# Quadrant-wise matmuls for the HGRN decay-level scores, with PSUM banks 4 to 7 zeroed at kernel start

A Trainium2 kernel in raw Bass, reviewed for correctness before it was run.

## The reference

~~~python
import math
import jax, jax.numpy as jnp
from jax import lax
import numpy as np
D_MODEL = 1024
BATCH = 1
SEQ = 256
DEPTH = 1
CHUNK = 64
D_RNN = 1280
H_RNN = 16
RNN_BLOCK = D_RNN // H_RNN
CONV_A = 4
LRU_C = 8.0
H_ATT = 16
HEAD_DIM = 64
D_ATT = H_ATT * HEAD_DIM
Q_BLOCK = 128
D_FF = 3 * D_MODEL
CONV_F = 3
N_BRANCH = 2
D_IN = 2 * D_RNN + 3 * D_ATT + H_ATT + N_BRANCH * D_MODEL
RMS_EPS = 1e-6
def rms_norm(x, gain):
    xf = x.astype(jnp.float32)
    y = xf * lax.rsqrt(jnp.mean(xf * xf, axis=-1, keepdims=True) + RMS_EPS)
    return (y * gain.astype(jnp.float32)).astype(x.dtype)
def causal_dwconv(x, w, b):
    k_w, c = w.shape
    y = lax.conv_general_dilated(
        x, w[:, None, :].astype(x.dtype), window_strides=(1,), padding=[(k_w - 1, 0)],
        dimension_numbers=("NWC", "WIO", "NWC"), feature_group_count=c)
    return y + b.astype(x.dtype)
def rg_lru(xc, w_a, b_a, w_x, b_x, lam):
    bsz, s, _ = xc.shape
    xb = xc.reshape(bsz, s, H_RNN, RNN_BLOCK)
    r = jax.nn.sigmoid(jnp.einsum("bshi,hij->bshj", xb, w_a).reshape(bsz, s, D_RNN) + b_a)
    i = jax.nn.sigmoid(jnp.einsum("bshi,hij->bshj", xb, w_x).reshape(bsz, s, D_RNN) + b_x)
    log_a = -LRU_C * r.astype(jnp.float32) * jax.nn.softplus(-lam.astype(jnp.float32))
    a = jnp.exp(log_a)
    b_term = jnp.sqrt(-jnp.expm1(2.0 * log_a)) * (i * xc).astype(jnp.float32)
    def combine(left, right):
        a1, h1 = left
        a2, h2 = right
        return a1 * a2, a2 * h1 + h2
    _, h = lax.associative_scan(combine, (a, b_term), axis=1)
    return h.astype(xc.dtype)
def forgetting_attention(q, k, v, f_logit):
    bsz, s, _ = q.shape
    q = q.reshape(bsz, s, H_ATT, HEAD_DIM).transpose(0, 2, 1, 3)
    k = k.reshape(bsz, s, H_ATT, HEAD_DIM).transpose(0, 2, 1, 3)
    v = v.reshape(bsz, s, H_ATT, HEAD_DIM).transpose(0, 2, 1, 3)
    cum = jnp.cumsum(jax.nn.log_sigmoid(f_logit.astype(jnp.float32)), axis=1).transpose(0, 2, 1)
    scale = 1.0 / math.sqrt(HEAD_DIM)
    outs = []
    for blk in range(s // Q_BLOCK):
        qs, qe = blk * Q_BLOCK, (blk + 1) * Q_BLOCK
        sc = jnp.einsum("bhqd,bhkd->bhqk", q[:, :, qs:qe], k[:, :, :qe]).astype(jnp.float32) * scale
        sc = sc + cum[:, :, qs:qe, None] - cum[:, :, None, :qe]
        allowed = jnp.arange(qe)[None, :] <= jnp.arange(qs, qe)[:, None]
        sc = jnp.where(allowed, sc, -jnp.inf)
        p = jax.nn.softmax(sc, axis=-1).astype(v.dtype)
        outs.append(jnp.einsum("bhqk,bhkd->bhqd", p, v[:, :, :qe]))
    o = jnp.concatenate(outs, axis=2)
    return o.transpose(0, 2, 1, 3).reshape(bsz, s, D_ATT)
def first_inputs(seed: int = 0) -> dict:
    key = jax.random.key(seed)
    ks = jax.random.split(key, 24)
    f32 = jnp.float32
    nrm = lambda k, shape, fan_in: jax.random.normal(k, shape, f32) * (fan_in ** -0.5)
    gain = lambda k: 1.0 + 0.05 * jax.random.normal(k, (DEPTH, D_MODEL), f32)
    small = lambda k, shape: 0.01 * jax.random.normal(k, shape, f32)
    u = jax.random.uniform(ks[9], (DEPTH, D_RNN), f32, 0.9, 0.999)
    a0 = u ** (1.0 / LRU_C)
    lru_lambda = jnp.log(a0) - jnp.log1p(-a0)
    return {
        "x": jax.random.normal(ks[0], (BATCH, SEQ, D_MODEL), f32),
        "mix_norm_pre": gain(ks[1]),
        "mix_norm_post": gain(ks[2]),
        "w_in": nrm(ks[3], (DEPTH, D_MODEL, D_IN), D_MODEL),
        "conv_a_w": nrm(ks[4], (DEPTH, CONV_A, D_RNN), CONV_A),
        "conv_a_b": small(ks[5], (DEPTH, D_RNN)),
        "w_rg_a": nrm(ks[6], (DEPTH, H_RNN, RNN_BLOCK, RNN_BLOCK), RNN_BLOCK),
        "b_rg_a": small(ks[7], (DEPTH, D_RNN)),
        "w_rg_x": nrm(ks[8], (DEPTH, H_RNN, RNN_BLOCK, RNN_BLOCK), RNN_BLOCK),
        "b_rg_x": small(ks[10], (DEPTH, D_RNN)),
        "lru_lambda": lru_lambda,
        "b_forget": jax.random.uniform(ks[11], (DEPTH, H_ATT), f32, 1.0, 4.0),
        "b_merge": small(ks[12], (DEPTH, N_BRANCH, D_MODEL)),
        "w_proj_a": nrm(ks[13], (DEPTH, D_RNN, D_MODEL), D_RNN),
        "w_proj_b": nrm(ks[14], (DEPTH, D_ATT, D_MODEL), D_ATT),
        "w_out": nrm(ks[15], (DEPTH, D_MODEL, D_MODEL), D_MODEL),
        "ffn_norm_pre": gain(ks[16]),
        "ffn_norm_post": gain(ks[17]),
        "w_up": nrm(ks[18], (DEPTH, D_MODEL, 2 * D_FF), D_MODEL),
        "conv_f_w": nrm(ks[19], (DEPTH, CONV_F, 2 * D_FF), CONV_F),
        "conv_f_b": small(ks[20], (DEPTH, 2 * D_FF)),
        "w_down": nrm(ks[21], (DEPTH, D_FF, D_MODEL), D_FF),
    }
def first_block(x, mix_norm_pre, mix_norm_post, w_in, conv_a_w, conv_a_b, w_rg_a, b_rg_a,
              w_rg_x, b_rg_x, lru_lambda, b_forget, b_merge, w_proj_a, w_proj_b, w_out,
              ffn_norm_pre, ffn_norm_post, w_up, conv_f_w, conv_f_b, w_down):
    offs = np.cumsum([D_RNN, D_RNN, D_ATT, D_ATT, D_ATT, H_ATT, D_MODEL]).tolist()
    for layer in range(DEPTH):
        h = rms_norm(x, mix_norm_pre[layer])
        proj = jnp.einsum("bsd,de->bse", h, w_in[layer])
        xa, ga, q, k, v, f_logit, g_a, g_b = jnp.split(proj, offs, axis=-1)
        xc = causal_dwconv(xa, conv_a_w[layer], conv_a_b[layer])
        hr = rg_lru(xc, w_rg_a[layer], b_rg_a[layer], w_rg_x[layer], b_rg_x[layer], lru_lambda[layer])
        y_a = jax.nn.gelu(ga) * hr
        y_b = forgetting_attention(q, k, v, f_logit + b_forget[layer])
        merged = (jax.nn.sigmoid(g_a + b_merge[layer, 0]) * jnp.einsum("bse,ed->bsd", y_a, w_proj_a[layer])
                  + jax.nn.sigmoid(g_b + b_merge[layer, 1]) * jnp.einsum("bse,ed->bsd", y_b, w_proj_b[layer]))
        mix_out = jnp.einsum("bsd,de->bse", merged, w_out[layer])
        x = x + rms_norm(mix_out, mix_norm_post[layer])
        h = rms_norm(x, ffn_norm_pre[layer])
        up = jnp.einsum("bsd,df->bsf", h, w_up[layer])
        up = causal_dwconv(up, conv_f_w[layer], conv_f_b[layer])
        gate, val = jnp.split(up, 2, axis=-1)
        ffn_out = jnp.einsum("bsf,fd->bsd", jax.nn.gelu(gate) * val, w_down[layer])
        x = x + rms_norm(ffn_out, ffn_norm_post[layer])
    return x
DEPTH_2 = 2
N_MIXERS = 2
N_A_LAYERS = (DEPTH_2 + 1) // 2
N_B_LAYERS = DEPTH_2 // 2
HGRN_EXPAND = 128
HGRN_HEADS = D_MODEL // HGRN_EXPAND
HGRN_FDIM = HGRN_HEADS * HGRN_EXPAND
HGRN_IDIM = D_MODEL // HGRN_HEADS
HGRN_CHUNK = 64
ATTN_HEADS = 8
ATTN_HEAD_DIM = D_MODEL // ATTN_HEADS
MOBA_BLOCK = 256
MOBA_TOPK = 3
MOBA_QCHUNK = 32
REL_BUCKETS = 32
REL_MAX_DISTANCE = 1024
D_FF_2 = -(-(8 * D_MODEL) // (3 * 256)) * 256
def rms_norm_2(x, g):
    xf = x.astype(jnp.float32)
    y = xf * lax.rsqrt(jnp.mean(xf * xf, axis=-1, keepdims=True) + RMS_EPS)
    return (y * g.astype(jnp.float32)).astype(x.dtype)
def t5_bucket(dist):
    n = jnp.maximum(dist, 0)
    max_exact = REL_BUCKETS // 2
    nf = jnp.maximum(n, max_exact).astype(jnp.float32)
    large = max_exact + (jnp.log(nf / max_exact) / math.log(REL_MAX_DISTANCE / max_exact)
                         * (REL_BUCKETS - max_exact)).astype(jnp.int32)
    large = jnp.minimum(large, REL_BUCKETS - 1)
    return jnp.where(n < max_exact, n, large)
def hgrn2_mixer(h, w_in, w_out, lb, out_norm):
    b_, s_, _ = h.shape
    f32 = jnp.float32
    proj = h @ w_in
    q, fz, inp, og = jnp.split(proj, [HGRN_FDIM, 2 * HGRN_FDIM, 2 * HGRN_FDIM + D_MODEL], axis=-1)
    q = jax.nn.silu(q.astype(f32))
    lbf = lb.astype(f32)
    f = lbf + (1.0 - lbf) * jax.nn.sigmoid(fz.astype(f32))
    k = 1.0 - f
    logf = jnp.log(f)
    nc = s_ // HGRN_CHUNK
    def to_chunks(t, d):
        return t.reshape(b_, nc, HGRN_CHUNK, HGRN_HEADS, d).transpose(1, 0, 3, 2, 4)
    qc = to_chunks(q, HGRN_EXPAND)
    kc = to_chunks(k, HGRN_EXPAND)
    gc = to_chunks(logf, HGRN_EXPAND)
    ic = to_chunks(inp.astype(f32), HGRN_IDIM)
    causal = jnp.tril(jnp.ones((HGRN_CHUNK, HGRN_CHUNK), dtype=bool))
    def step(state, xs):
        qb, kb, gb, ib = xs
        cum = jnp.cumsum(gb, axis=2)
        diff = cum[:, :, :, None, :] - cum[:, :, None, :, :]
        decay = jnp.exp(jnp.where(causal[:, :, None], diff, -jnp.inf))
        scores = jnp.einsum('bhtn,bhsn,bhtsn->bhts', qb, kb, decay)
        o = (jnp.einsum('bhts,bhsd->bhtd', scores, ib)
             + jnp.einsum('bhtn,bhnd->bhtd', qb * jnp.exp(cum), state))
        last = cum[:, :, -1:, :]
        state = (state * jnp.exp(last[:, :, 0, :, None])
                 + jnp.einsum('bhsn,bhsd->bhnd', kb * jnp.exp(last - cum), ib))
        return state, o
    s0 = jnp.zeros((b_, HGRN_HEADS, HGRN_EXPAND, HGRN_IDIM), f32)
    _, o = lax.scan(step, s0, (qc, kc, gc, ic))
    o = o.transpose(1, 0, 3, 2, 4).reshape(b_, s_, D_MODEL)
    o = rms_norm_2(o, out_norm) * jax.nn.sigmoid(og.astype(f32))
    return (o.astype(h.dtype) @ w_out).astype(h.dtype)
def moba_mixer(h, w_in, w_out, rel_table):
    b_, s_, _ = h.shape
    f32 = jnp.float32
    nh, dh = ATTN_HEADS, ATTN_HEAD_DIM
    q, k, v = jnp.split(h @ w_in, 3, axis=-1)
    heads = lambda t: t.reshape(b_, s_, nh, dh).transpose(0, 2, 1, 3)
    q, k, v = heads(q), heads(k), heads(v)
    nb = -(-s_ // MOBA_BLOCK)
    pad = nb * MOBA_BLOCK - s_
    kp = jnp.pad(k, ((0, 0), (0, 0), (0, pad), (0, 0)))
    vp = jnp.pad(v, ((0, 0), (0, 0), (0, pad), (0, 0)))
    kb = kp.reshape(b_, nh, nb, MOBA_BLOCK, dh)
    vb = vp.reshape(b_, nh, nb, MOBA_BLOCK, dh)
    kmean = jnp.mean(kb.astype(f32), axis=3)
    scale = dh ** -0.5
    nqc = s_ // MOBA_QCHUNK
    qch = q.reshape(b_, nh, nqc, MOBA_QCHUNK, dh).transpose(2, 0, 1, 3, 4)
    bi = jnp.arange(b_)[:, None, None, None]
    hi = jnp.arange(nh)[None, :, None, None]
    table_t = rel_table.T
    topk = min(MOBA_TOPK, nb)
    kk = topk * MOBA_BLOCK
    def chunk(args):
        c, qb = args
        q0 = c * MOBA_QCHUNK
        qpos = q0 + jnp.arange(MOBA_QCHUNK)
        j = q0 // MOBA_BLOCK
        gate = jnp.einsum('bhqd,bhnd->bhqn', qb.astype(f32), kmean)
        gate = jnp.where(jnp.arange(nb) < j, gate, -jnp.inf)
        _, sel = lax.top_k(gate, topk)
        sel_ok = jnp.arange(topk) < j
        ks = kb[bi, hi, sel]
        vs = vb[bi, hi, sel]
        s_sel = jnp.einsum('bhqd,bhqkpd->bhqkp', qb, ks).astype(f32) * scale
        kpos_sel = sel[..., None] * MOBA_BLOCK + jnp.arange(MOBA_BLOCK)
        bias_sel = table_t[hi[..., None], t5_bucket(qpos[:, None, None] - kpos_sel)]
        s_sel = jnp.where(sel_ok[:, None], s_sel + bias_sel.astype(f32), -jnp.inf)
        kown = lax.dynamic_slice_in_dim(kp, j * MOBA_BLOCK, MOBA_BLOCK, axis=2)
        vown = lax.dynamic_slice_in_dim(vp, j * MOBA_BLOCK, MOBA_BLOCK, axis=2)
        dist_own = qpos[:, None] - (j * MOBA_BLOCK + jnp.arange(MOBA_BLOCK))[None, :]
        bias_own = rel_table[t5_bucket(dist_own)].transpose(2, 0, 1).astype(f32)
        s_own = jnp.einsum('bhqd,bhpd->bhqp', qb, kown).astype(f32) * scale + bias_own
        s_own = jnp.where(dist_own >= 0, s_own, -jnp.inf)
        logits = jnp.concatenate([s_sel.reshape(b_, nh, MOBA_QCHUNK, kk), s_own], axis=-1)
        p = jax.nn.softmax(logits, axis=-1).astype(vb.dtype)
        p_sel = p[..., :kk].reshape(b_, nh, MOBA_QCHUNK, topk, MOBA_BLOCK)
        p_own = p[..., kk:]
        return (jnp.einsum('bhqkp,bhqkpd->bhqd', p_sel, vs)
                + jnp.einsum('bhqp,bhpd->bhqd', p_own, vown))
    o = lax.map(chunk, (jnp.arange(nqc), qch))
    o = o.transpose(1, 0, 3, 2, 4).reshape(b_, s_, D_MODEL)
    return (o @ w_out).astype(h.dtype)
def swiglu(h, w13, w2):
    g, u = jnp.split(h @ w13, 2, axis=-1)
    return ((jax.nn.silu(g) * u) @ w2).astype(h.dtype)
def second_inputs(seed: int = 0) -> dict:
    key = jax.random.key(seed)
    ks = jax.random.split(key, 14)
    nrm = lambda k, shape, fan_in: jax.random.normal(k, shape, jnp.float32) * (fan_in ** -0.5)
    gain = lambda k, shape: 1.0 + 0.02 * jax.random.normal(k, shape, jnp.float32)
    return {
        "x": jax.random.normal(ks[0], (BATCH, SEQ, D_MODEL), jnp.float32),
        "norm_mix": gain(ks[1], (DEPTH_2, D_MODEL)),
        "norm_ffn": gain(ks[2], (DEPTH_2, D_MODEL)),
        "hgrn_w_in": nrm(ks[3], (N_A_LAYERS, D_MODEL, 2 * HGRN_FDIM + 2 * D_MODEL), D_MODEL),
        "hgrn_lb_logits": 1.0 + 0.1 * jax.random.normal(ks[4], (N_A_LAYERS + 1, HGRN_FDIM), jnp.float32),
        "hgrn_out_norm": gain(ks[5], (N_A_LAYERS, D_MODEL)),
        "hgrn_w_out": nrm(ks[6], (N_A_LAYERS, D_MODEL, D_MODEL), D_MODEL),
        "moba_w_in": nrm(ks[7], (N_B_LAYERS, D_MODEL, 3 * D_MODEL), D_MODEL),
        "moba_w_out": nrm(ks[8], (N_B_LAYERS, D_MODEL, D_MODEL), D_MODEL),
        "rel_bias_table": 0.5 * jax.random.normal(ks[9], (REL_BUCKETS, ATTN_HEADS), jnp.float32),
        "ffn_w13": nrm(ks[10], (DEPTH_2, D_MODEL, 2 * D_FF_2), D_MODEL),
        "ffn_w2": nrm(ks[11], (DEPTH_2, D_FF_2, D_MODEL), D_FF_2),
        "final_norm": gain(ks[12], (D_MODEL,)),
    }
def second_block(x, norm_mix, norm_ffn, hgrn_w_in, hgrn_lb_logits, hgrn_out_norm, hgrn_w_out,
              moba_w_in, moba_w_out, rel_bias_table, ffn_w13, ffn_w2, final_norm):
    lb_all = jnp.cumsum(jax.nn.softmax(hgrn_lb_logits.astype(jnp.float32), axis=0), axis=0)[:N_A_LAYERS]
    h = x
    for layer in range(DEPTH_2):
        y = rms_norm_2(h, norm_mix[layer])
        idx = layer // N_MIXERS
        if layer % N_MIXERS == 0:
            y = hgrn2_mixer(y, hgrn_w_in[idx], hgrn_w_out[idx], lb_all[idx], hgrn_out_norm[idx])
        else:
            y = moba_mixer(y, moba_w_in[idx], moba_w_out[idx], rel_bias_table)
        h = h + y
        h = h + swiglu(rms_norm_2(h, norm_ffn[layer]), ffn_w13[layer], ffn_w2[layer])
    return rms_norm_2(h, final_norm)
def setup_inputs(seed=0):
    out = dict(first_inputs(seed))
    for name, value in second_inputs(seed + 1).items():
        if name != "x":
            out[name + "_2"] = value
    return out
def reference(
    x, mix_norm_pre, mix_norm_post, w_in, conv_a_w, conv_a_b, w_rg_a, b_rg_a, w_rg_x, b_rg_x,
    lru_lambda, b_forget, b_merge, w_proj_a, w_proj_b, w_out, ffn_norm_pre, ffn_norm_post, w_up,
    conv_f_w, conv_f_b, w_down, norm_mix_2, norm_ffn_2, hgrn_w_in_2, hgrn_lb_logits_2,
    hgrn_out_norm_2, hgrn_w_out_2, moba_w_in_2, moba_w_out_2, rel_bias_table_2, ffn_w13_2,
    ffn_w2_2, final_norm_2,
):
    x = first_block(
        x, mix_norm_pre, mix_norm_post, w_in, conv_a_w, conv_a_b, w_rg_a, b_rg_a, w_rg_x,
        b_rg_x, lru_lambda, b_forget, b_merge, w_proj_a, w_proj_b, w_out, ffn_norm_pre,
        ffn_norm_post, w_up, conv_f_w, conv_f_b, w_down,
    )
    return second_block(
        x, norm_mix_2, norm_ffn_2, hgrn_w_in_2, hgrn_lb_logits_2, hgrn_out_norm_2, hgrn_w_out_2,
        moba_w_in_2, moba_w_out_2, rel_bias_table_2, ffn_w13_2, ffn_w2_2, final_norm_2,
    )
_drawn_inputs = setup_inputs
def setup_inputs(seed=0):
    import zlib
    import numpy as np
    out = dict(_drawn_inputs(seed))
    spreads = {}
    factors = {'b_rg_a': 8.0,
     'b_rg_x': 8.0,
     'b_merge': 8.0,
     'conv_f_b': 5.976,
     'norm_mix_2': 6.742,
     'norm_ffn_2': 4.567,
     'hgrn_lb_logits_2': 8.0,
     'hgrn_out_norm_2': 8.0,
     'final_norm_2': 2.832}
    for name, (base, spread) in spreads.items():
        noise = np.random.default_rng([zlib.crc32(name.encode()), seed]).standard_normal(out[name].shape)
        drawn = base * np.exp(spread * noise) if base else spread * noise
        out[name] = __import__('jax').numpy.asarray(drawn.astype(out[name].dtype))
    for name, factor in factors.items():
        out[name] = (out[name] * factor).astype(out[name].dtype)
    return out
~~~

## The kernel before

This version passed the check below.

Parts that the change does not touch are left out, as marked.

~~~python
from contextlib import ExitStack
import concourse.bass as bass
from concourse import mybir
F32 = mybir.dt.float32
F32R = mybir.dt.float32r
I32 = mybir.dt.int32
ACT = mybir.ActivationFunctionType
ALU = mybir.AluOpType
AX = mybir.AxisListType
P = 128
S = 256
D = 1024
C = D // P
D_RNN = 1280
R = D_RNN // P
RNN_BLOCK = 80
H_FOX, DH_FOX = 16, 64
H_MOBA, DH_MOBA = 8, 128
BUCKETS = 32
F1 = 3 * D // P
F2 = 2816 // P
EPS = 1e-6
LRU_C = 8.0
NEG = -1.0e30
TINY = 1.0e-18
BLK = 8
RING = 4
BANKS = 4
HI_AHEAD, LO_AHEAD = 4, 3
PHASES = [("xa", R, R), ("v", C, C), ("gates", 8, 0), ("ga", R, R), ("qk", 2 * C, 2 * C), ("sa", C, C), ("sb", C, C),
# ... lines 31 to 34 left out
PART, TILE = {}, {}
# ... lines 36 to 39 left out
PARTS, TILES = _p, _t
GATE_IN = [[0, 1], [0, 1, 2], [1, 2, 3], [2, 3, 4], [3, 4]]
GATE_PARTS = [[0, 1, 2], [3, 4]]
COLS, NCOL = {}, 0
# ... lines 44 to 49 left out
EXT = 3 * P
LEVELS, TAKEN = 8, 6
UNITS = 82
def build(nc, stream, par_d, x_d, wf_d, table_d, onehot_d, ident_d, mask_d, lmask_d, out_d):
    scr = nc.dram_tensor("bias_rows", [H_MOBA, P, EXT], F32, kind="Internal")
    row = nc.dram_tensor("bias_row", [H_MOBA, EXT], F32, kind="Internal")
    with ExitStack() as ctx:
        def sb(name, shape, dt=F32):
            return ctx.enter_context(nc.sbuf_tensor(name, shape, dt))
        def sem(name):
            return ctx.enter_context(nc.semaphore(name))
# ... lines 61 to 65 left out
        F = sb("work", [P, UNITS, S])
# ... lines 67 to 77 left out
        bank = [ctx.enter_context(nc.psum_tensor(f"bank{i}", [P, 512], F32)) for i in range(8)]
# ... lines 79 to 82 left out
        X = F[:, 52:60, :]
        RSTD = F[:, 81, :]
        SQT, ACC, SQL = F[:, 24, :], F[:, 25, :], F[:, 26, :]
        M = F[:, 12:20, :]
        SQ, HT = F[:, 60:68, :], F[:, 32:40, :]
# ... lines 88 to 90 left out
        XA, GA, XC = F[:, 0:10, :], F[:, 0:10, :], F[:, 10:20, :]
        QZ = [F[:, 20:28, :], F[:, 52:60, :]]
        KZ, V = [F[:, 28:36, :], F[:, 44:52, :]], F[:, 36:44, :]
        WF_HI, WF_LO = (u[:, 2 * R + 2, 0:C * H_FOX] for u in (u_hi, u_lo))
        CUM_ROW = [KZ[0][DH_FOX:DH_FOX + 1, :, :], KZ[1][0:1, :, :]]
        SGA, SGB = F[:, 44:52, :], F[:, 52:60, :]
        RG, IG, ASQ = F[:, 60:70, :], F[:, 70:80, :], att_pt[:, :, 0:S]
        PRA, PRB = F[:, 70:78, :], F[:, 0:8, :]
        LOW = F[:, 27:31, :]
        UB, YB, GB, PB, GR = F[:, 0:4, :], F[:, 4:8, :], F[:, 8:10, :], F[:, 10:12, :], F[:, 0:2, :]
        FG, CUM, KK, QS = F[:, 0:8, :], F[:, 8:16, :], F[:, 16:24, :], F[:, 24:32, :]
        INP, OG = F[:, 32:40, :], F[:, 40:48, :]
        LM = flat(F[:, 48:51, :]).bitcast(I32).rearrange("p (l z j) -> p l z j", l=TAKEN, z=2)
        EB = [F[:, 0:8, :], F[:, 60:68, :]]
        PD = F[:, 68:76, :]
        PX = F[:, 76:80, :].rearrange("p u (z t) -> p (u z) t", z=2)
        ONES_ROW = F[:, 80, :]
        OH = F[:, 16:24, :]
        CK, LK = KK, OG
        def toks(ap):
            return flat(ap).rearrange("p (z c t) -> p z c t", z=2, c=C)
        U_CUM, U_KK, U_CK, U_QS, U_PD, U_EB = 8, 16, 16, 24, 68, (0, 60)
# ... lines 113 to 129 left out
        H_REV, RSTD_REV = u_two[:, 2 * C:3 * C, :, 0:P], F[:, 51, 0:P]
        h_turned, rstd_turned = sem("h_turned"), sem("rstd_turned")
        FG_T, CUM_T, KK_T, CK_T, QS_T, PD_T = (toks(x) for x in (FG, CUM, KK, CK, QS, PD))
        EB_T = [toks(x) for x in EB]
        MQ, MK, MV = F[:, 0:8, :], F[:, 8:16, :], F[:, 32:40, :]
        BIAS = flat(F[:, 68:80, :]).rearrange("p (h e) -> p h e", h=H_MOBA)
# ... lines 136 to 141 left out
        RCOL = der[:, 64:66]
        D_TINY = 66
# ... lines 144 to 198 left out
        NORMS = {n: i for i, n in enumerate(["mix", "post", "ffn", "post2", "n0", "o", "f0", "n1", "f1", "final"])}
        X_SRC = {"ffn": (x_ready, 0), "n0": (x_ready, C), "f0": (x_ready, 2 * C), "n1": (evacuated, TILE["down1"]),
                 "f1": (evacuated, TILE["mo"]), "final": (evacuated, TILE["down2"])}
        PAIR_SUMS = ["mix", "ffn", "n0"]
        POOL_SUMS = ["post", "post2", "o", "f0", "n1", "f1", "final"]
        LAST_BY_ACT = ["post", "post2", "final"]
        NEXT = {"mix": "mix_pre", "ffn": "ffn_pre", "n0": "norm_mix", "f0": "norm_ffn", "n1": "norm_mix",
                "f1": "norm_ffn"}
        GAIN0 = {"mix": 0, "ffn": 0, "n0": 0, "f0": 0, "n1": C, "f1": C}
        SCANS = {}
# ... lines 209 to 214 left out
        HALVES = {"up1": 0, "up2": 2 * F2}
        H_COUNT = {n: 8 * i for i, n in enumerate(["mix", "ffn", "n0", "f0", "n1", "f1"])}
        @block.sync
        def _(sp):
            sp.dma_start(par[:, :], par_d).then_inc(par_in, 16)
            for n in range(RING):
                if n < 2:
                    half = slice(n * C // 2, (n + 1) * C // 2)
                    sp.dma_start(X[:, half, :], x_d[:, half, :]).then_inc(x_in[n], 16)
                sp.dma_start(raw[:, n, :], stream[n]).then_inc(landed[n], 16)
# ... lines 225 to 236 left out
        def _(act):
            A = nc.scalar.activation
# ... lines 239 to 467 left out
            def level_decay(l):
                if l == LEVELS:
                    act.wait_ge(arg_ready, 2 * (l - 2) + 1)
                    A(EB_T[0][:, 0, :, :], EB_T[0][:, 0, :, :], ACT.Exp)
# ... lines 472 to 475 left out
            def take_wide(l):
                b = 2 ** l
                h = b // 2
                for g in range(2):
# ... lines 480 to 482 left out
                    for z in range(2):
                        for n in range(P // b):
                            rows = slice(n * b + z * h, n * b + z * h + h)
                            cols = slice(n * b + (1 - z) * h, n * b + (1 - z) * h + h)
                            last = A(PD_T[rows, z, 4 * g:4 * g + 4, cols], src[rows, z, :, n * h:(n + 1) * h], ACT.Copy)
                    last.then_inc(lev_sel, 1)
            def gate_tile(t):
# ... lines 490 to 507 left out
            for g in range(2):
                act.wait_ge(lev_mm, 2 * LEVELS + g + 1)
                A(PX[:, 4 * g:4 * g + 4, :], bank[4 + g][:, :].rearrange("p (h t) -> p h t", h=4),
                  ACT.Copy).then_inc(px_copied, 1)
# ... lines 512 to 558 left out
            feed("down1", 3, "n1")
            rms("n1", columns=True)
            act.wait_ge(col_ready, 3)
            for n in range(0, C, 2):
# ... lines 563 to 567 left out
                if s % 2 and s >= 3:
                    exps(H_FOX + (s - 3) // 2)
                multiplied(PART["mqk"] + s)
                hi(0, 0, PART["mqk"] + s + HI_AHEAD)
                if s % 2 == 0 and s >= 4:
                    copy_pt(H_FOX + n - 1)
            head_out(H_FOX + 5, 5)
            copy_pt(H_FOX + 6)
            exps(H_FOX + 7)
            head_out(H_FOX + 6, 6)
            copy_pt(H_FOX + 7)
            head_out(H_FOX + 7, 7)
            feed("mo", 1, "f1")
            rms("f1")
            swiglu("up2")
            for j in range(3 * C):
                multiplied(PART["down2"] + j)
                if j % 3 == 2 and j // 3 < C - 1:
                    low_half(TILE["down2"] + j // 3)
                hi(0, 0, PART["down2"] + j + HI_AHEAD)
                if j == 3 * C - 4:
                    A(touch, touch, ACT.Sqrt)
                if j % 3 == 2:
                    c = j // 3
                    act.wait_ge(evacuated, TILE["down2"] + c + 1)
                    if c == C - 1:
                        A(SQL, X[:, c, :], ACT.Square).then_inc(last_sq, 1)
                    A(HT[:, c, :], X[:, c, :], ACT.Copy, scale=col("final", c)).then_inc(fin_scaled, 1)
            rms("final")
            for c in range(0, C, 2):
                act.wait_ge(ht_ready, len([x for x in range(c + 2) if x % 4 != 3]))
                if c + 1 >= 3:
                    act.wait_ge(ht_pool, (c + 2) // 4)
                act.dma_start(out_d[:, c:c + 2, :], HT[:, c:c + 2, :]).then_inc(out_done, 16)
            act.wait_ge(out_done, 16 * (C // 2))
        @block.vector
        def _(dve):
            v = nc.vector
            chain = Chain(dve, dve_step)
            def lo(i, m, c):
                if isinstance(i, int) and c >= PARTS:
                    return
                slot = c % RING
                dve.wait_ge(hi_ready, lin(i, m, c + 1))
                v.tensor_tensor(w_lo[:, slot, :], raw[:, slot, :], w_hi[:, slot, :].bitcast(F32),
                                ALU.subtract).then_inc(lo_ready, 1)
            def multiplied(c, i=0, m=0):
                dve.wait_ge(part_done, lin(i, m, c + 1))
            def out_of(t):
                return bank[t % BANKS][:, 0:S]
            def step(name, j):
                lo(0, 0, PART[name] + j + LO_AHEAD)
            def columns(n):
                dve.wait_ge(col_mm, n)
                v.tensor_copy(RCOL, bank[4][:, S:S + 2]).then_inc(col_ready, 1)
            def rstd(norm, with_columns=False):
                dve.wait_ge(rms_ready, NORMS[norm] + 1)
                v.reciprocal(RSTD, RSTD).then_inc(rstd_ready, 1)
                if with_columns:
                    dve.wait_ge(col_rms, 1)
                    v.reciprocal(RCOL, RCOL).then_inc(col_ready, 1)
                dve.wait_ge(rstd_ready, NORMS[norm] + 1)
            def h_low(norm, c):
                dve.wait_ge(hh_ready, H_COUNT[norm] + c + 1)
                v.scalar_tensor_tensor(out=h_lo[:, c, :], in0=X[:, c, :], scalar=col(NEXT[norm], GAIN0[norm] + c),
                                       in1=h_hi[:, c, :].bitcast(F32), op0=ALU.mult,
                                       op1=ALU.subtract).then_inc(hl_ready, 1)
            def normed(dst, t):
                v.tensor_tensor(dst, out_of(t), RSTD, ALU.mult).then_inc(evacuated, 1)
            def add_normed(norm, gain, n0, after):
                rstd(norm)
                def scaled(c):
                    if c % 2 == 0:
                        dve.wait_ge(evacuated, TILE["wo" if norm == "post" else "down"] + c + 1)
                        v.tensor_tensor(M[:, c, :], M[:, c, :], RSTD, ALU.mult).then_inc(post_t, 1)
                scaled(0)
                for c in range(C):
                    if c + 1 < C:
                        scaled(c + 1)
                    if c % 2:
                        dve.wait_ge(post_pool, (n0 + c + 1) // 2)
                    else:
                        dve.wait_ge(post_t, (n0 + c) // 2 + 1)
                    v.scalar_tensor_tensor(out=X[:, c, :], in0=M[:, c, :], scalar=col(gain, c), in1=X[:, c, :],
                                           op0=ALU.mult, op1=ALU.add).then_inc(x_ready, 1)
                    if c >= 1:
                        h_low(after, c - 1)
                h_low(after, C - 1)
            v.memset(der[:, D_TINY:D_TINY + 1], TINY)
            v.memset(der[:, D_EPS - 1:D_EPS + 1], EPS).then_inc(der_ready, 1)
            v.memset(ones[:, :], 1.0).then_inc(ones_ready, 1)
            dve.wait_ge(par_in, 16)
            for c in range(C):
                h_low("mix", c)
                if c % 4 == 3:
                    lo(0, 0, c // 4)
            l0, l1 = (par[:, COLS["lb"] + C * r:COLS["lb"] + C * r + C] for r in range(2))
            chain.wait(v.tensor_tensor(der[:, D_LB:D_LB + C], l0, l1, ALU.max))
            for r, l in enumerate((l0, l1)):
                v.tensor_tensor(der[:, D_E + C * r:D_E + C * r + C], l, der[:, D_LB:D_LB + C],
                                ALU.subtract).then_inc(der_ready, 1)
            dve.wait_ge(wf_in, 16)
            v.tensor_copy(WF_HI, wf[:, :]).then_inc(wf_split, 1)
            dve.wait_ge(wf_split, 1)
            v.tensor_tensor(WF_LO, wf[:, :], WF_HI.bitcast(F32), ALU.subtract).then_inc(wf_split, 1)
            lo(0, 0, 2)
            step("xa", 0)
            rstd("mix")
            for p in range(R // 2):
                pair = (2 * p, 2 * p + 1)
                for t in pair:
                    multiplied(PART["xa"] + t)
                    normed(XA[:, t, :], TILE["xa"] + t)
                for t in pair:
                    if t >= 1:
                        step("xa", t)
                if p == 3:
                    columns(1)
                for j in (1, 2, 3):
                    for t in pair:
                        if j == 1:
                            dve.wait_ge(xc_tap, t + 1)
                        else:
                            dve.wait_ge(tap_step, 4 * p + 2 * (j - 2) + t % 2 + 1)
                        ins = v.scalar_tensor_tensor(out=XC[:, t, j:S], in0=XA[:, t, 0:S - j],
                                                     scalar=col("conv_w", (3 - j) * R + t), in1=XC[:, t, j:S],
                                                     op0=ALU.mult, op1=ALU.add)
                        ins.then_inc(taps_done if j == 3 else tap_step, 1)
            def parameters():
                lam = par[:, COLS["lam"]:COLS["lam"] + R]
                dve.wait_ge(sp_ln, 1)
                chain.wait(v.tensor_scalar(der[:, D_NSP:D_NSP + R], lam, -1.0, 0.0, ALU.mult, ALU.max))
                chain.wait(v.tensor_tensor(der[:, D_SP:D_SP + R], der[:, D_SP:D_SP + R], der[:, D_NSP:D_NSP + R],
                                           ALU.add))
                chain.wait(v.tensor_scalar(der[:, D_NSP:D_NSP + R], der[:, D_SP:D_SP + R], -LRU_C, None, ALU.mult))
                v.tensor_scalar(der[:, D_SP:D_SP + R], der[:, D_SP:D_SP + R], LRU_C, None,
                                ALU.mult).then_inc(der_ready, 1)
                dve.wait_ge(lb_exp, 2)
                e0, e1 = (der[:, D_E + C * r:D_E + C * r + C] for r in range(2))
                chain.wait(v.tensor_tensor(e1, e0, e1, ALU.add))
                chain.wait(v.reciprocal(e1, e1))
                chain.wait(v.tensor_tensor(der[:, D_LB:D_LB + C], e0, e1, ALU.mult))
                v.tensor_scalar(der[:, D_1LB:D_1LB + C], der[:, D_LB:D_LB + C], -1.0, 1.0, ALU.mult,
                                ALU.add).then_inc(der_ready, 1)
            def forget_sums():
                dve.wait_ge(f_ln, 1)
                z, az = att_s[0:H_FOX, 0, 0:S], att_s[0:H_FOX, 1, 0:S]
                chain.wait(v.tensor_scalar(z, z, 0.0, None, ALU.min))
                chain.wait(v.tensor_tensor(az, az, z, ALU.subtract))
                chain.wait(v.memset(z, 1.0))
                v.tensor_tensor_scan(ncum[:, :], z, az, 0.0, ALU.mult, ALU.add).then_inc(cum_ready, 1)
            for n in range(C):
                step("v", n)
                if n == 0:
                    dve.wait_ge(f_mm, 1)
                    v.tensor_tensor(att_s[0:H_FOX, 0, 0:S], bank[7][0:H_FOX, 0:S], RSTD[0:H_FOX, :],
                                    ALU.mult).then_inc(f_normed, 1)
            for n in range(8):
                step("gates", n)
                if n == 0:
                    forget_sums()
                if n == 4:
                    parameters()
            def lru_gain(t):
                dve.wait_ge(square_done, t + 1)
                v.scalar_tensor_tensor(out=XC[:, t, :], in0=ASQ[:, t % 2, :], scalar=1.0, in1=XC[:, t, :],
                                       op0=ALU.add, op1=ALU.mult).then_inc(gain_done, 1)
            def lru_scan(t):
                dve.wait_ge(b_done, t + 1)
                v.tensor_tensor_scan(XC[:, t, :], RG[:, t, :], IG[:, t, :], 0.0, ALU.mult,
                                     ALU.add).then_inc(scan_done, 1)
            def lru_lo(t):
                dve.wait_ge(yah, t + 1)
                v.tensor_tensor(u_lo[:, R + t, :], GA[:, t, :], u_hi[:, R + t, :].bitcast(F32),
                                ALU.subtract).then_inc(yal, 1)
            def maxima(n):
                b = n % 2
                dve.wait_ge(s_evac, 2 * n + 2)
                for j, (a, e) in enumerate([(0, P), (P, EXT)]):
                    v.tensor_reduce(stat_s[:, b, j:j + 1], att_s[:, b, a:e], AX.X, ALU.max).then_inc(mx_done, 1)
                dve.wait_ge(mx_done, 2 * n + 2)
                v.tensor_scalar(stat_s[:, b, 2:4], stat_s[:, b, 0:2], -1.0, None, ALU.mult).then_inc(negmax, 1)
# ... lines 750 to 782 left out
            for s in range(4 * C):
# ... lines 784 to 796 left out
                elif s % 2:
                    for o in (0, DH_FOX):
                        rows = slice(o, o + DH_FOX)
                        ins = v.tensor_tensor(KZ[o // DH_FOX][rows, t, :], out_of(TILE["qk"] + s)[rows, :], RSTD[rows, :],
                                              ALU.mult)
                    ins.then_inc(evacuated, 1)
                else:
                    for o in (0, DH_FOX):
                        rows = slice(o, o + DH_FOX)
                        ins = v.scalar_tensor_tensor(out=QZ[o // DH_FOX][rows, t, :], in0=out_of(TILE["qk"] + s)[rows, :],
                                                     scalar=DH_FOX ** -0.5, in1=RSTD[rows, :], op0=ALU.mult,
                                                     op1=ALU.mult)
                    ins.then_inc(evacuated, 1)
# ... lines 810 to 856 left out
            rstd("ffn")
            up_pair(0, 0, first=True)
            up_pair(0, 1)
            with dve.Fori(1, 2 * F1 // 4) as i:
# ... lines 861 to 911 left out
            def level_args(l):
                dve.wait_ge(lev_mm, 2 * (l - 1))
                if l == LEVELS:
                    v.tensor_tensor(EB_T[0][:, 0, :, :], CUM_T[:, 0, :, P - 1:P].to_broadcast([P, C, P]),
                                    CK_T[:, 0, :, :], ALU.subtract).then_inc(arg_ready, 1)
# ... lines 917 to 919 left out
            def level_queries(l):
                dve.wait_ge(dec_ready, l - 1)
                up, q = ((EB_T[0][:, 1, :, :], QS_T[:, 1, :, :]) if l == LEVELS else
                         (packed_queries(U_EB[l % 2], l), later(U_QS, l)))
                v.tensor_tensor(up, up, q, ALU.mult).then_inc(x_up, 1)
# ... lines 925 to 953 left out
            step("hi", 1)
            for l in range(3, LEVELS + 1):
                level_args(l)
                if l - 2 < TAKEN:
# ... lines 958 to 1041 left out
            step("mv", 0)
            rstd("n1", with_columns=True)
            dve.wait_ge(bias_in, 32)
            v.tensor_tensor(BIAS, BIAS, mask[:, :].rearrange("p (o e) -> p o e", o=1).to_broadcast([P, H_MOBA, EXT]),
# ... lines 1046 to 1084 left out
        def _(pool):
# ... lines 1086 to 1146 left out
            def squares(norm, src, count, n0):
                N = C - 1 if norm in LAST_BY_ACT else C
# ... lines 1149 to 1216 left out
        def _(pe):
            mm = nc.tensor.matmul
            def three(t, slot, b, r_two, start, stop, wide=False):
                s = slice(b * P, (b + 1) * P)
                if wide:
                    pair, own = bank[t % BANKS][:, :], bank[t % BANKS][:, 0:S]
# ... lines 1223 to 1226 left out
                    if stop:
                        last = mm(pair, w_hi[:, slot, s], both, start=False, stop=True)
                    return last
                out = bank[t % BANKS][:, 0:S] if isinstance(t, int) else t
# ... lines 1231 to 1250 left out
            def stat(norm, columns=False):
                pe.wait_ge(acc_ready, POOL_SUMS.index(norm) + 1)
                last = mm(bank[4][:, 0:S], ones[:, :], ACC, start=True, stop=norm not in LAST_BY_ACT)
                if norm in LAST_BY_ACT:
                    pe.wait_ge(last_sq, LAST_BY_ACT.index(norm) + 1)
                    last = mm(bank[4][:, 0:S], ones[:, :], SQL, start=False, stop=True)
                if columns:
                    for tok in range(2):
                        last = mm(bank[4][:, S + tok:S + tok + 1], ACC[:, tok * P:(tok + 1) * P], ones[:, 0:1],
                                  start=True, stop=True)
                last.then_inc(stat_done, 1)
            def keep_clock(n):
                for _ in range(n):
                    mm(bank[5][:, S:S + P], ones[:, :], ones[:, :], start=True, stop=True)
            def pair_stat(norm):
                for n, b in ((3, 3), (4, 5), (5, 7)):
# ... lines 1267 to 1269 left out
            def columns(norm):
# ... lines 1271 to 1273 left out
                for tok in range(2):
                    row = RSTD_REV[0:1, :] if tok and norm == "n0" else RSTD[0:1, tok * P:(tok + 1) * P]
                    last = mm(bank[4][:, S + tok:S + tok + 1], row, ones[0:1, 0:1], start=True, stop=True)
                last.then_inc(col_mm, 1)
            def after_norm(norm, name, n, wide=False):
# ... lines 1279 to 1302 left out
            def token_tile(c, t, n, tok, low=None, n0=0, rev=False):
# ... lines 1304 to 1307 left out
                out = bank[(t + n + tok) % BANKS][:, 0:S].rearrange("p (z f) -> p z f", z=2)
                ts = slice(tok * P, (tok + 1) * P)
                for b in range(BLK):
                    if low is not None:
                        pe.wait_ge(low, n0 + b + 1)
                    f = slice(b * P, (b + 1) * P)
                    x_hi, x_lo = (H_REV[:, b, 0, :], H_REV[:, b, 1, :]) if rev else (h_hi[:, b, ts], h_lo[:, b, ts])
                    mm(out, x_hi, w_hi[:, s0:s0 + 2, f], start=(b == 0), stop=False)
# ... lines 1316 to 1336 left out
            pe.wait_ge(tab_in, 32)
            mm(bank[5][0:H_MOBA, 0:EXT], table, onehot, start=True, stop=True).then_inc(ext_mm, 1)
            for t in range(2, R):
                if t == 6:
# ... lines 1341 to 1343 left out
            for c in range(C):
                ws, out = slice(c * H_FOX, (c + 1) * H_FOX), bank[7][0:H_FOX, 0:S]
                mm(out, WF_HI[:, ws], h_hi[:, c, :], start=(c == 0), stop=False)
                mm(out, WF_HI[:, ws], h_lo[:, c, :], start=False, stop=False)
# ... lines 1348 to 1368 left out
            pe.wait_ge(cum_ready, 1)
            for b in range(2):
                last = nc.tensor.transpose(bank[7][:, b * H_FOX:(b + 1) * H_FOX], ncum[:, b * P:(b + 1) * P],
                                           ident[0:H_FOX, 0:H_FOX])
            last.then_inc(cumt_mm, 1)
            tiles(PART["ga"], TILE["ga"], 8)
            for t in range(8, R):
                tile(0, PART["ga"] + t, TILE["ga"] + t)
            def transposes(n):
                b = n % 2
                pe.wait_ge(p_ready, 2 * n + 2)
                if n >= 1:
                    pe.wait_ge(pt_copied, n)
                for j in range(3):
                    ks = slice(j * P, (j + 1) * P)
                    last = nc.tensor.transpose(bank[6][:, ks], att_s[:, b, ks], ident[:, :])
                last.then_inc(pt_mm, 1)
            def fox_scores(h):
                t, out = h // 2, bank[4 + h % 2]
                pe.wait_ge(evacuated, TILE["qk"] + 2 * t + 2)
                if h >= 2:
                    pe.wait_ge(s_evac, 2 * h - 2)
                for a, e, qb in ((0, P, 0), (P, EXT, 1)):
                    last = mm(out[:, a:e], QZ[h % 2][:, t, qb * P:(qb + 1) * P], KZ[h % 2][:, t, 0:e - a], start=True,
                              stop=True)
                last.then_inc(s_mm, 1)
            def values(n, out, vt):
                pe.wait_ge(pt_copied, n + 1)
                pt = att_pt[:, n % 2, :]
                mm(out[:, 0:P], vt(0), pt[:, 0:P], start=True, stop=True)
                mm(out[:, P:S], vt(0), pt[:, P:2 * P], start=True, stop=False)
                mm(out[:, P:S], vt(1), pt[:, 2 * P:EXT], start=False, stop=True).then_inc(pv_mm, 1)
            def fox_values(t):
                pe.wait_ge(pt_copied, 2 * t + 2)
                if t >= 1:
                    pe.wait_ge(y_lo, t)
                def part(q, kb, pk, start, stop):
                    for h in (2 * t, 2 * t + 1):
                        o = h % 2 * DH_FOX
                        vt = flat(V[:, 4 * kb:4 * kb + 4, :])[:, h * DH_FOX:(h + 1) * DH_FOX]
                        last = mm(bank[7][o:o + DH_FOX, q * P:(q + 1) * P], vt, att_pt[:, h % 2, pk * P:(pk + 1) * P],
                                  start=start, stop=stop)
                    return last
                part(0, 0, 0, True, True)
                part(1, 0, 1, True, False)
                part(1, 1, 2, False, True).then_inc(pv_mm, 2)
            pe.wait_ge(gates_evac, 2 * R)
            pe.wait_ge(cumt_ready, 1)
            pe.wait_ge(cum_rows, 32)
            pe.wait_ge(k_zero, 2)
            pe.wait_ge(qz_one, 2)
            for s in range(3 * C):
                tile(0, PART["qk"] + s, TILE["qk"] + s)
                if 0 <= s - 4 < H_FOX:
                    transposes(s - 4)
                if 0 <= s - 2 < H_FOX:
                    fox_scores(s - 2)
                if 0 <= s - 5 < H_FOX and s % 2 == 0:
                    fox_values((s - 6) // 2)
            tiles(PART["sb"], TILE["sb"], C)
            for t in range(C):
                for k in range(R):
                    n, b = divmod(R * t + k, BLK)
                    if b == 0:
                        pe.wait_ge(lo_ready, PART["pa"] + n + 1)
                    if t == 0:
                        pe.wait_ge(yal, k + 1)
                    if k == 0:
                        free_bank(0, 0, TILE["pa"] + t)
                    last = three(TILE["pa"] + t, (PART["pa"] + n) % RING, b, u_two[:, R + k, :, :], k == 0, k == R - 1)
                    if b == BLK - 1:
                        last.then_inc(part_done, 1)
            pe.wait_ge(y_lo, C)
            tiles(PART["pb"], TILE["pb"], C, u_two)
            tile(0, PART["wo"], TILE["wo"], low=ml)
            for t in range(1, C):
                tile(0, PART["wo"] + t, TILE["wo"] + t)
            stat("post")
            keep_clock(20)
            after_norm("ffn", "up", 2 * F1)
            down("down", F1, 0)
            stat("post2")
            keep_clock(20)
            after_norm("n0", "hf", 2 * C)
            columns("n0")
            def pair_mm(l):
                keys, queries = (KK_T, early(U_QS, 1)) if l == 0 else (EB_T[1], later(U_QS, 1))
                for g in range(2):
                    for c in range(4 * g, 4 * g + 4):
                        for z in range(2):
                            o = z * S + c % 4 * (P // 2)
                            last = mm(bank[4 + 2 * l + g][:, o:o + P // 2], keys[:, z, c, :],
                                      queries[:, z, c * (P // 2):(c + 1) * (P // 2), 0], start=True, stop=True)
                    last.then_inc(lev_mm, 1)
            def level_mm(l):
                keys = EB_T[l % 2][:, 0, :, :]
                queries = EB_T[l % 2][:, 1, :, :].rearrange("p c t -> p (c t)").rearrange("p (z c j) -> p z c j", z=2, c=C)
                pe.wait_ge(x_up, l - 1)
                for g in range(2):
                    pe.wait_ge(lev_sel, 2 * (l - 2) + g + 1)
                    out = bank[4 + 2 * (l % 2) + g][:, :].rearrange("p (z c j) -> p z c j", z=2, c=4)
                    for c in range(4 * g, 4 * g + 4):
                        last = mm(out[:, :, c % 4, :], keys[:, c, :], queries[:, :, c, :], start=True, stop=True)
                    last.then_inc(lev_mm, 1)
            def across_mm():
                pe.wait_ge(x_up, LEVELS - 1)
                for g in range(2):
                    pe.wait_ge(lev_sel, 2 * (LEVELS - 2) + g + 1)
                    for j in range(4):
                        c = 4 * g + j
                        last = mm(bank[4 + g][:, j * P:(j + 1) * P], EB_T[0][:, 0, c, :], EB_T[0][:, 1, c, ::-1],
                                  start=True, stop=True)
                    last.then_inc(lev_mm, 1)
            def hi_tile(n, tok):
                token_tile(PART["hi"], TILE["hi"], n, tok, rev=tok == 1)
            def hg_tile(t):
                tile(0, PART["hg"] + t, TILE["hg"] + t)
            hi_tile(0, 0)
            pe.wait_ge(h_turned, C)
            pe.wait_ge(k_ready, C)
            pe.wait_ge(q_ready, C)
            pe.wait_ge(col_ready, 2)
            pair_mm(0)
            hi_tile(0, 1)
            pe.wait_ge(pair_keys, 2)
            pair_mm(1)
            for l in range(2, LEVELS):
                n = 2 * (l - 1)
                for j in range(2):
                    if n < C:
                        hi_tile(n, j)
                    else:
                        hg_tile(n - C + j)
                level_mm(l)
            hg_tile(6)
            across_mm()
            hg_tile(7)
            def head(c):
                out = bank[5 + c % 3]
                if c >= 3:
                    pe.wait_ge(o_sq, c - 2)
                def it(tok):
                    return flat(INP[:, 4 * tok:4 * tok + 4, :])[:, c * P:(c + 1) * P]
                mm(out[:, 0:P], it(0), PD_T[:, 0, c, :], start=True, stop=True)
                mm(out[:, P:S], it(0), PX[:, c, :], start=True, stop=False)
                mm(out[:, P:S], it(1), PD_T[:, 1, c, ::-1], start=False, stop=True).then_inc(o_mm, 1)
            def out_blocks(b):
                for t in range(3):
                    tile(0, PART["ho"] + t, TILE["ho"] + t, u_two, oh_lo, 0, range(b, b + 1))
            pe.wait_ge(lev_sel, 2 * LEVELS)
            pe.wait_ge(px_copied, 2)
            for c in range(C):
                head(c)
                if c >= 2:
                    out_blocks(c - 2)
            out_blocks(C - 2)
            stat("o")
            out_blocks(C - 1)
            for t in range(3, C):
                tile(0, PART["ho"] + t, TILE["ho"] + t, u_two)
            after_norm("f0", "up1", 2 * F2, wide=True)
            down("down1", F2, F1)
            for n in range(0, C, 2):
                for tok in range(2):
                    token_tile(PART["mv"], TILE["mv"], n, tok, hl_ready if n + tok == 0 else None, H_COUNT["n1"])
                    if n + tok == 0:
                        stat("n1", columns=True)
            def moba_scores(h):
                out = bank[4 + h % 2]
                pe.wait_ge(evacuated, TILE["mqk"] + 2 * h + 2)
                pe.wait_ge(s_evac, 2 * (H_FOX + h) - 2)
                mm(out[:, 0:P], MQ[:, h, 0:P], MK[:, h, 0:P], start=True, stop=True)
                mm(out[:, P:EXT], MQ[:, h, P:S], MK[:, h, :], start=True, stop=True).then_inc(s_mm, 1)
            def moba_values(h):
                pe.wait_ge(y_lo, C + h)
                values(H_FOX + h, bank[7][:, 0:S], lambda kb: flat(MV[:, 4 * kb:4 * kb + 4, :])[:, h * P:(h + 1) * P])
            for s in range(2 * C):
                tile(0, PART["mqk"] + s, TILE["mqk"] + s)
                if s % 2 == 0 and s >= 4:
                    transposes(H_FOX + (s - 4) // 2)
                if s % 2 == 0 and s >= 2:
                    moba_scores((s - 2) // 2)
                if s % 2 and s >= 5:
                    moba_values((s - 5) // 2)
            transposes(H_FOX + 6)
            moba_scores(7)
            moba_values(6)
            def first(t, blocks):
                tile(0, PART["mo"] + t, TILE["mo"] + t, u_two, y_lo, C, blocks)
            first(0, range(0, 6))
            first(1, range(0, 3))
            transposes(H_FOX + 7)
            first(1, range(3, 6))
# ... lines 1562 to 1567 left out
            for t in range(3, C):
                tile(0, PART["mo"] + t, TILE["mo"] + t, u_two)
            after_norm("f1", "up2", 2 * F2, wide=True)
            down("down2", F2, F1 + F2)
            stat("final")
# ... lines 1573 to 1581 left out
def kernel(**inputs):
# ... lines 1583 to 1586 left out
    def parts_of(w):
# ... lines 1588 to 1590 left out
        for j in range(per):
            rows = w[j * BLK * P:(j + 1) * BLK * P]
            kb = rows.shape[0] // P
            out[:, j, :, :kb, :] = rows.reshape(kb, P, n // P, P).transpose(2, 1, 0, 3)
        return out.reshape(-1, P, BLK * P)
    def packed(w):
# ... lines 1597 to 1599 left out
    def gate_parts(w):
        out = np.zeros((2, 2, P, BLK, P), np.float32)
        for g in range(2):
            dense = np.zeros((5 * P, 5 * P), np.float32)
            for h in range(8):
                s = slice(h * RNN_BLOCK, (h + 1) * RNN_BLOCK)
                dense[s, s] = w[8 * g + h]
            for n, tiles in enumerate(GATE_PARTS):
# ... lines 1608 to 1661 left out
    aps = [nc.dram_tensor("in_" + n, x.shape, mybir.dt.from_np(x.dtype), kind="ExternalInput").ap()
           for n, x in arrays.items()]
    out = nc.dram_tensor("out", (P, C, S), F32, kind="ExternalOutput").ap()
# ... lines 1665 to 1669 left out
~~~

## The change

Each decay level needs only the score blocks near the diagonal, yet the matmuls computed all 128 key rows against every packed query. The change splits each of these matmuls into four 32-row column tiles. Each tile streams only the queries its key quadrant needs, so the tiles can overlap in the array and stream fewer columns. Parts of the banks are then no longer written at each level, so banks 4 to 7 are set to zero once at the start, and the later selection reads only defined memory.

~~~diff
--- before.py
+++ after.py
@@ -654,9 +654,12 @@
                         h_low(after, c - 1)
                 h_low(after, C - 1)
             v.memset(der[:, D_TINY:D_TINY + 1], TINY)
             v.memset(der[:, D_EPS - 1:D_EPS + 1], EPS).then_inc(der_ready, 1)
+            v.memset(bank[5][:, :], 0.0)
             v.memset(ones[:, :], 1.0).then_inc(ones_ready, 1)
+            for b in (4, 6, 7):
+                v.memset(bank[b][:, :], 0.0)
             dve.wait_ge(par_in, 16)
             for c in range(C):
                 h_low("mix", c)
                 if c % 4 == 3:
@@ -1455,11 +1458,13 @@
                 keys, queries = (KK_T, early(U_QS, 1)) if l == 0 else (EB_T[1], later(U_QS, 1))
                 for g in range(2):
                     for c in range(4 * g, 4 * g + 4):
                         for z in range(2):
-                            o = z * S + c % 4 * (P // 2)
-                            last = mm(bank[4 + 2 * l + g][:, o:o + P // 2], keys[:, z, c, :],
-                                      queries[:, z, c * (P // 2):(c + 1) * (P // 2), 0], start=True, stop=True)
+                            for q in range(4):
+                                o, rows = z * S + c % 4 * (P // 2) + 16 * q, slice(32 * q, 32 * q + 32)
+                                n = c * (P // 2) + 16 * q
+                                last = mm(bank[4 + 2 * l + g][rows, o:o + 16], keys[:, z, c, rows],
+                                          queries[:, z, n:n + 16, 0], start=True, stop=True)
                     last.then_inc(lev_mm, 1)
             def level_mm(l):
                 keys = EB_T[l % 2][:, 0, :, :]
                 queries = EB_T[l % 2][:, 1, :, :].rearrange("p c t -> p (c t)").rearrange("p (z c j) -> p z c j", z=2, c=C)
@@ -1467,9 +1472,16 @@
                 for g in range(2):
                     pe.wait_ge(lev_sel, 2 * (l - 2) + g + 1)
                     out = bank[4 + 2 * (l % 2) + g][:, :].rearrange("p (z c j) -> p z c j", z=2, c=4)
                     for c in range(4 * g, 4 * g + 4):
-                        last = mm(out[:, :, c % 4, :], keys[:, c, :], queries[:, :, c, :], start=True, stop=True)
+                        for q in range(4):
+                            rows = slice(32 * q, 32 * q + 32)
+                            if l == LEVELS - 1:
+                                z, js = slice(q // 2, q // 2 + 1), slice(0, P // 2)
+                            else:
+                                z, js = slice(0, 2), slice(16 * q, 16 * q + 16)
+                            last = mm(out[rows, z, c % 4, js], keys[:, c, rows], queries[:, z, c, js], start=True,
+                                      stop=True)
                     last.then_inc(lev_mm, 1)
             def across_mm():
                 pe.wait_ge(x_up, LEVELS - 1)
                 for g in range(2):
~~~

## The check

The check is the build for the chip, then a run in the instruction-level simulator with its race detector on. The run must end, and the outputs must be finite and agree with the reference within bounds. The ways it can end:

A. it passes
B. a data race: two accesses to the same memory (SBUF, PSUM or DRAM) that nothing orders, a PSUM bank conflict among them
C. a semaphore race: a wait that different increments can meet, or an increment or clear that is not ordered with a wait and can change what the wait sees
D. deadlock or hang: instructions wait on each other for ever, whether the build finds the cycle, the simulator stops, or the run times out
E. NaN or inf turns up in an output or on the way
F. wrong values: finite, but they differ from the reference by more than the check allows
G. a read of memory that was never written or still holds another tile's data, or an access out of bounds
H. the build refuses the kernel: no space, an operand or instruction that the hardware rules do not allow, or a check of the builder such as low-precision accumulation
I. the chip stops the program with an error

## The review, before the run

**Which part of each level is consumed.** `take_wide` states the geometry. With `b = 2 ** l` and `h = b // 2`, block n uses key rows `n*b + z*h` to `+h` and packed columns `n*h:(n+1)*h`. The key tile is shared by both token halves: first half-blocks belong to z=0, second half-blocks to z=1.

- `pair_mm`, levels 0 and 1: the even or odd queries of tokens 32q..32q+31 are packed at 16q..16q+15. The new `n = c * (P // 2) + 16 * q` and output column `+ 16 * q` agree. Safe.
- Levels 2 to 5: b is at most 32, so a block stays inside one quadrant and its columns n*h stay in [16q, 16q+16). Safe.
- Level 7: b=128, h=64. z=0 needs rows 0:64 and z=1 needs rows 64:128, each with columns 0:64. `slice(q // 2, q // 2 + 1)` with `slice(0, P // 2)` gives exactly this. Safe.
- Level 6: b=64, h=32. The needs are q0: z=0, columns 0:32; q1: z=1, columns 0:32; q2: z=0, columns 32:64; q3: z=1, columns 32:64.

The test `if l == LEVELS - 1` catches only level 7, so level 6 takes the `else` branch with `js = slice(16 * q, 16 * q + 16)`. Quadrant 0 gets 0:16, q1 gets 16:32, q2 gets 32:48 and q3 gets 48:64, for both z. Half of the needed columns are never computed, and half of what is computed belongs to the wrong z.

**Is level 6 really consumed this way?** `TAKEN = 6`, and `LM` holds six masks, for levels 0 to 5. The DVE guard `l - 2 < TAKEN` agrees. Levels 6 and 7 therefore go through `take_wide`, which copies `src[rows, z, :, n * h:(n + 1) * h]` with no mask. For n=0, z=0 that is rows 0:32, columns 0:32, so columns 16:32 reach `PD_T` unwritten by this level.

**What those columns hold.** Level 6 uses banks 4 and 5. Levels 0, 2 and 4 now skip the same off-diagonal columns there. Bank 4 columns 0:256 last held statistics sums (`mm(bank[4][:, 0:S], ones[:, :], ...)`), which are sums of squares over 1024 features. Bank 5 holds old attention scores and `keep_clock` results of 128 in columns 256:384. All are finite, and large beside real scores. The zeros from startup are long overwritten. `head` multiplies `PD_T` into the values, so the HGRN output is wrong well beyond rounding.

**Startup memsets.** Bank 5 is zeroed before the `ones_ready` increment, and `keep_clock` needs `ones`. Banks 4, 6 and 7 have no increment of their own but precede every `h_low("mix", c)` on the in-order DVE. The `der` TINY memset already relies on a later increment in the same way. The first PE use of bank 4 is presumably the mix statistics, after a tile that waits on `hl_ready`. That wait is in omitted lines, so a small race risk remains. Bank 7 (forget logits) and bank 6 come later.

**Uninitialised reads.** The memsets cover all 512 columns and 128 partitions, so every word read has been written. The Trainium skill's PSUM page says that a start flag clears written bits but not data, so earlier finite data remains readable. Each new matmul has `start=True, stop=True`, so nothing accumulates.

**Semaphores.** `lev_mm` still gets one increment per g per level, from the last matmul. Waits on `lev_sel` and `x_up` are unchanged. The reuse order of banks 4/5 and 6/7 is unchanged.

**Hardware rules.** Outputs start at partitions 0, 32, 64 and 96, which the Trainium skill's TensorE page allows as column tiles. The free sizes in `level_mm` match: [2, 16] and [1, 64] on both sides.

**Least trusted place:** the `else` branch of `level_mm` at l=6.

A 4%, B 5%, C 1%, D 1%, E 2%, F 83%, G 2%, H 2%, I 0%.

Forecast: F.

## The result

The version gave wrong values.

~~~text
output 0 (1, 256, 1024): relative error 7.081e-01 (under 2e-2 is asked for); farthest at (0, 124, 425): 9.266302108764648 for -8.743021011352539
~~~

## The repair

A later version passed the same check. Against the failing version:

~~~diff
--- before.py
+++ after.py
@@ -1471,18 +1471,20 @@
                 pe.wait_ge(x_up, l - 1)
                 for g in range(2):
                     pe.wait_ge(lev_sel, 2 * (l - 2) + g + 1)
                     out = bank[4 + 2 * (l % 2) + g][:, :].rearrange("p (z c j) -> p z c j", z=2, c=4)
                     for c in range(4 * g, 4 * g + 4):
                         for q in range(4):
                             rows = slice(32 * q, 32 * q + 32)
                             if l == LEVELS - 1:
                                 z, js = slice(q // 2, q // 2 + 1), slice(0, P // 2)
+                            elif l == LEVELS - 2:
+                                z, js = slice(q % 2, q % 2 + 1), slice(32 * (q // 2), 32 * (q // 2) + 32)
                             else:
                                 z, js = slice(0, 2), slice(16 * q, 16 * q + 16)
                             last = mm(out[rows, z, c % 4, js], keys[:, c, rows], queries[:, z, c, js], start=True,
                                       stop=True)
                     last.then_inc(lev_mm, 1)
             def across_mm():
                 pe.wait_ge(x_up, LEVELS - 1)
                 for g in range(2):
                     pe.wait_ge(lev_sel, 2 * (LEVELS - 2) + g + 1)
~~~

## Why

The fault is in `level_mm`. Its only special case is `if l == LEVELS - 1`, so level 6 falls into the `else` branch with `z, js = slice(0, 2), slice(16 * q, 16 * q + 16)`. That slice is right only while a block of 2^l tokens fits inside one 32-row quadrant, which holds up to level 5.

`take_wide` shows what level 6 needs. It has b = 64 and h = 32, and copies `src[rows, z, :, n * h:(n + 1) * h]` with rows from `n * b + z * h`:

- Rows 0:32 (q = 0) need z = 0, columns 0:32. The matmul writes 0:16, so 16:32 is missing.
- Rows 32:64 (q = 1) need z = 1, columns 0:32. The matmul writes 16:32, so 0:16 is missing.
- Rows 64:96 (q = 2) need z = 0, columns 32:64. The matmul writes 32:48, so 48:64 is missing.
- Rows 96:128 (q = 3) need z = 1, columns 32:64. The matmul writes 48:64, so 32:48 is missing.

Each quadrant computes 32 columns, 16 for each z. Only 16 of them are among the 32 that it must supply, so half of the level-6 scores are never computed.

No mask hides this. `TAKEN = 6` gives six masks, and levels 6 and 7 are copied by rectangle. Level 6 uses banks 4 and 5, since `4 + 2 * (l % 2) + g` gives 4 and 5. Levels 0, 2 and 4 use the same banks and now write only columns 16q to 16q+15 of each 64-column group in quadrant q, so they do not fill the missing places either. The copy therefore takes older finite bank contents into `PD_T`. `head` multiplies `PD_T` with the values, so the HGRN output is wrong.

The reported farthest point fits, weakly. For z = 0 and n = 1, packed columns 32:64 land in `PD_T` columns 96:128, and the missing 48:64 land in 112:128. Token 124 lies there. Later layers mix tokens, so this is not proof.

The repair adds one branch for `l == LEVELS - 2`: `z, js = slice(q % 2, q % 2 + 1), slice(32 * (q // 2), 32 * (q // 2) + 32)`. For q = 0 to 3 this yields exactly the four rectangles listed above. It is a cure, because every word that `take_wide` reads at level 6 is now written by that level's own matmuls. It still computes 32 columns per quadrant, so it adds no work.

The repaired version keeps the four bank memsets, the split `pair_mm`, the level-7 branch and the `else` branch for levels 2 to 5 unchanged, and it passed. None of those was at fault.

The exact stale values are not settled. Printed code puts statistics sums in bank 4 columns 0:256 and `keep_clock` products of 128 in bank 5 columns 256:384. Lines left out may also write these banks, and some columns may still hold the startup zeros. Zeros in the missing places would also lose half of the level-6 scores. The size of the error, 7.081e-01, cannot be split between missing terms and stale terms.

## On a chip

The fault would do harm on a chip too: half of the level-6 scores would be whatever the banks held before, and the output would be wrong with no error raised. This rests on the kernel's indexing, and on the Trainium skill's PSUM page, which says that a start-flagged matmul clears written bits and leaves the other data readable.

## The review in hindsight

The review named the cause and the right letter. The deciding step was to tabulate what `take_wide` reads at each level and compare it with the slice that each quadrant computes. That table showed level 6 as the one level caught by neither the block-inside-a-quadrant argument nor the level-7 branch. The check that `TAKEN = 6` leaves level 6 unmasked closed the escape that the wrong columns might be selected away.

One sentence goes further than the code shows: "The zeros from startup are long overwritten." For bank 4 columns 384:512, no printed line between the startup memset and the levels writes to them, and other writers may be among the lines left out. The forecast does not depend on it, since zeros there would also be wrong.

The startup race it kept open for the memsets did not materialise: the repaired version keeps them and passed with the race detector on.

## What to carry to other kernels

When a full matmul is cut down to the parts that a later step consumes, write out, for every level or loop value, the rectangle that the consumer takes after any mask and the rectangle that is now written, and require the first to lie inside the second. Pay most attention to sizes between the small regular case and the explicitly handled extreme, here a block of 64 between 32-row quadrants and the full 128 rows. Zero-filling a bank once makes such reads defined but does not make them correct, so a missing piece shows up as wrong values and not as an uninitialised read.
